# A change to a kernel

A Trainium2 kernel in Tile. Each change is traced through the code before it is run; then its result is given, and at the end why.

## The inputs

From the reference program:

~~~python
D_MODEL = 1024
BATCH = 1
SEQ = 1024
DEPTH = 1
GRID_W = 64
N_HEADS = 8
HEAD_DIM = 64
ATTN_WIDTH = N_HEADS * HEAD_DIM
CONV_WIDTH = D_MODEL // 2
CONV_K = 3
WIN_ROWS_MAX = 8
WIN_COLS = 16
Q_COL_BLOCK = 16
KEY_COL_SPAN = 32
D_FF = 4 * D_MODEL
EPS = 1e-6
NEG_INF = -1e30
PROJ_SPLITS = [ATTN_WIDTH, ATTN_WIDTH, ATTN_WIDTH, CONV_WIDTH, CONV_WIDTH, CONV_WIDTH, D_MODEL]
PROJ_WIDTH = 3 * ATTN_WIDTH + 3 * CONV_WIDTH + 2 * D_MODEL
kernel_name = "hybrid_natten2d_shortconv_gated_encoder"
_drawn_inputs = setup_inputs
def setup_inputs(seed: int = 0) -> dict:
    key = jax.random.key(seed)
    ks = jax.random.split(key, 16)
    f32 = jnp.float32
    def nrm(k, shape, scale):
        return jax.random.normal(k, shape, f32) * scale
    return {
        "x": nrm(ks[0], (BATCH, SEQ, D_MODEL), 1.0),
        "norm1_g": 1.0 + nrm(ks[1], (DEPTH, D_MODEL), 0.02),
        "w_in": nrm(ks[2], (DEPTH, D_MODEL, PROJ_WIDTH), D_MODEL ** -0.5),
        "q_norm_g": 1.0 + nrm(ks[3], (DEPTH, HEAD_DIM), 0.02),
        "k_norm_g": 1.0 + nrm(ks[4], (DEPTH, HEAD_DIM), 0.02),
        "rpb": nrm(ks[5], (DEPTH, N_HEADS, 2 * WIN_ROWS_MAX - 1, 2 * WIN_COLS - 1), 0.5),
        "conv_w": nrm(ks[6], (DEPTH, CONV_K, CONV_WIDTH), CONV_K ** -0.5),
        "w_attn_branch": nrm(ks[7], (DEPTH, ATTN_WIDTH, D_MODEL), ATTN_WIDTH ** -0.5),
        "w_conv_branch": nrm(ks[8], (DEPTH, CONV_WIDTH, D_MODEL), CONV_WIDTH ** -0.5),
        "w_o": nrm(ks[9], (DEPTH, D_MODEL, D_MODEL), D_MODEL ** -0.5),
        "norm2_g": 1.0 + nrm(ks[10], (DEPTH, D_MODEL), 0.02),
        "w_mlp_in": nrm(ks[11], (DEPTH, D_MODEL, D_FF), D_MODEL ** -0.5),
        "w_mlp_out": nrm(ks[12], (DEPTH, D_FF, D_MODEL), D_FF ** -0.5),
    }
def setup_inputs(seed=0):
    import zlib
    import numpy as np
    out = dict(_drawn_inputs(seed))
    spreads = {}
    factors = {'norm1_g': 2.842, 'q_norm_g': 22.906, 'k_norm_g': 28.354, 'norm2_g': 12.19, 'rpb': 34.065}
    for name, (base, spread) in spreads.items():
        noise = np.random.default_rng([zlib.crc32(name.encode()), seed]).standard_normal(out[name].shape)
        drawn = base * np.exp(spread * noise) if base else spread * noise
        out[name] = __import__('jax').numpy.asarray(drawn.astype(out[name].dtype))
    for name, factor in factors.items():
        out[name] = (out[name] * factor).astype(out[name].dtype)
    return out
~~~

## The kernel

This version passes the check below. Parts that the changes do not touch are left out, as marked.

~~~python
from contextlib import ExitStack
from itertools import islice
import numpy as np
import concourse.bass as bass
import concourse.tile as tile
from concourse import mybir
from concourse._compat import with_exitstack
F32 = mybir.dt.float32
F16 = mybir.dt.float16
BF16 = mybir.dt.bfloat16
I32 = mybir.dt.int32
AF = mybir.ActivationFunctionType
OP = mybir.AluOpType
AX = mybir.AxisListType.X
D = 1024
S = 1024
H = 8
HD = 64
FF = 4096
EPS = 1e-6
NEG = -1e30
EXP = 0x7F800000
def plan():
    def block(w, groups, per=2, tiles=8, first=0):
        return [(w, first + k, per, groups) for k in range(0, tiles, per)]
# ... lines 26 to 41 left out
def encoder_block(ctx: ExitStack, tc: tile.TileContext, x, weights, cols, gqk, rel, masks, out):
    nc = tc.nc
    V, A, G, T, SP = nc.vector, nc.scalar, nc.gpsimd, nc.tensor, nc.sync
    base = ctx.enter_context(tc.tile_pool(name="base", bufs=1))
    rawp = ctx.enter_context(tc.tile_pool(name="rawp", bufs=5))
    wsp = ctx.enter_context(tc.tile_pool(name="wsp", bufs=2))
    dram = ctx.enter_context(tc.tile_pool(name="dram", bufs=1, space=bass.MemoryType.DRAM))
    psum = ctx.enter_context(tc.tile_pool(name="psum", bufs=2, space=bass.MemoryType.PSUM))
    ctx.enter_context(tc.manual_schedule())
    banks = {"d": 3, "s": 3, "o": 2}
    def bank(tag):
        return psum.tile([128, 512], F32, name="ps_" + tag, tag=tag, bufs=banks[tag])
    def bank16(tag):
        return psum.tile([128, 1024], F16, name="ps16_" + tag, tag=tag, bufs=banks[tag])
    rc = [0]
    def anybank():
        rc[0] += 1
        return bank("dsodsods"[rc[0] % 8])
    sc = base.tile([128, 512], F32, name="sc")
    sci = sc.bitcast(I32)
    area = {"keep": [0, 0, 144], "prep": [144, 144, 240], "tmp": [240, 240, 512]}
    def cols_of(kind, n):
        a = area[kind]
        if a[1] + n > a[2]:
            assert kind != "keep"
            a[1] = a[0]
        a[1] += n
        return slice(a[1] - n, a[1])
    def keep(n=1):
        return cols_of("keep", n)
    def tmp(n=1):
        return cols_of("tmp", n)
    def at(c, i, n=1):
        return slice(c.start + i, c.start + i + n)
    def mul(a, b, out=None):
        out = out or tmp(a.stop - a.start)
        V.tensor_tensor(sc[:, out], sc[:, a], sc[:, b], op=OP.mult)
        return out
    def pow2(mx, top, s, inv, floor=True, more=0):
        if floor:
            V.tensor_scalar(sc[:, mx], sc[:, mx], 1e-30, None, op0=OP.max)
            yield
        V.tensor_scalar(sci[:, inv], sci[:, mx], EXP, None, op0=OP.bitwise_and)
        yield
        V.tensor_scalar(sci[:, s], sci[:, inv], -1.0, float((254 + top) << 23), op0=OP.mult, op1=OP.add)
        V.tensor_scalar(sci[:, inv], sci[:, inv], 1.0, float(-(top + more) * (1 << 23)), op0=OP.mult, op1=OP.add)
        yield
    fg, bg = [], []
    WAIT = "w"
    def advance(g):
        try:
            return next(g) or True
        except StopIteration:
            return False
    def step(n=1):
        for _ in range(n):
            for g in list(fg):
                if not advance(g):
                    fg.remove(g)
    def tick(n=1):
        for _ in range(n):
            i = 0
            while i < len(bg):
                r = advance(bg[i])
                if not r:
                    bg.pop(i)
                elif r == WAIT and side[0]:
                    i += 1
                else:
                    break
    def drain():
        while fg:
            step()
    def flush():
        forced[0] = True
        while bg:
            tick()
            step()
        forced[0] = False
    late, units, forced, side = [], [0], [False], [False]
    work = [0]
    def apart(mark, n=3, of=units):
        while of[0] < mark + n and not forced[0]:
            yield WAIT
    def built(*chs):
        forced[0] = True
        while not all(ch.split for ch in chs):
            tick()
            step()
        forced[0] = False
    ones, turn = base.tile([128, 132], BF16, name="ones"), [0]
    V.memset(ones, 1.0)
    def ones_col():
        turn[0] = (turn[0] + 1) % 4
        return ones[:, 128 + turn[0]:129 + turn[0]]
    def all_sum(a, out, bk, floor, lag=1):
        T.matmul(bk[:, 0:1], ones[:, 0:128], a, start=True, stop=True)
        yield
        yield from apart(units[0], lag)
        V.tensor_scalar(sc[:, out], bk[:, 0:1], floor, None, op0=OP.max)
        yield
# ... lines 143 to 155 left out
    def settle():
        while late:
            late.pop(0)()
    wpool = {"ws": wsp}
    loads, loaded, done, vhome = [], [0], [0], []
    def load_into(t, ch, p):
        m = ch.widths[p][0] * ch.widths[p][1]
        SP.dma_start(t, bass.AP(tensor=weights.tensor, offset=weights.offset + ch.offs[p], ap=[[m, 128], [1, m]]))
    def load_upto(n):
        while loaded[0] < min(n, len(loads)):
            ch, p = loads[loaded[0]]
            loaded[0] += 1
            t = rawp.tile([128, 1024], F32, name="raw")
            load_into(t[:, :ch.widths[p][0] * ch.widths[p][1]], ch, p)
            ch.raw.append(t)
    class Chunk:
        def __init__(self, kind, widths, tag, rows, half, more):
            self.kind, self.bank = kind, {"V": "o", "Q": "o", "K": "s", "C": "d"}.get(kind)
            self.tag, self.rows, self.widths, self.more = tag, rows, widths, more
            self.offs = []
            self.raw, self.ready, self.half, self.pool = [], more > 0, half, () if half is None else (1,)
            self.split = False
        def prep(self):
# ... lines 179 to 183 left out
            if self.kind in "QKCG":
                self.parts = wsp.tile([128, 2, tot], F16, name="w16_ws", tag="ws")
# ... lines 186 to 194 left out
                yield from apart(units[0], 2 if self.kind == "Q" else 3)
                yield from all_sum(c, b, bank(self.bank) if self.bank else anybank(), 1e-36)
                yield from pow2_half(b, 14, s, self.inv, more=self.more)
            else:
# ... lines 199 to 204 left out
            if self.half is not None:
                if not self.half:
                    vhome.append(wsp.tile([128, 2, 2, tot], F16, name="w16_v", tag="ws"))
                self.parts = vhome[0][:, self.half]
            elif self.kind not in "QKCG":
                self.parts = wpool[self.tag].tile([128, 2, tot], F16, name="w16_" + self.tag, tag=self.tag)
# ... lines 211 to 217 left out
            for it in todo + [None]:
# ... lines 219 to 229 left out
                if it:
                    p, parts, f = it
                    if p in self.pool:
                        scaled[p] = w1p.tile([128, 1024], F32, name="scaled", bufs=1)
# ... lines 234 to 242 left out
        def largest(self, rm, a, b):
# ... lines 244 to 258 left out
            if self.kind != "V":
                yield from apart(units[0], 3 if self.kind != "O" else 1 + (self is cO[1]))
            yield from all_sum(c, b, bank(self.bank) if self.bank else anybank(), 1e-30, self.kind != "V")
    def push(*chunks):
        for ch in chunks:
            bg.append(ch.prep())
# ... lines 265 to 269 left out
    for (kind, j), pieces in plan():
# ... lines 271 to 274 left out
        for p, (k, w) in enumerate(ch.widths):
            ch.offs.append(offset)
            if kind != "X" and (kind, j) != ("1", 0):
                loads.append((ch, p))
            offset += 128 * k * w
# ... lines 280 to 283 left out
    cQ, cK = chunks["Q", 0], chunks["K", 0]
    cG.bank = cA[0].bank = cB[0].bank = "d"
    pqk, pln = ExitStack(), ExitStack()
    wqk = pqk.enter_context(tc.tile_pool(name="pqk", bufs=2, side="right"))
    w1p = pln.enter_context(tc.tile_pool(name="pln", bufs=2, side="right"))
    xt = base.tile([128, 8, D], F32, name="xt", tag="Q")
    u16 = base.tile([128, 4, 2, D], F16, name="u16", tag="K")
    def load_x(b):
        SP.dma_start(xt[:, b], x[b * 128:(b + 1) * 128, :])
    gq = wqk.tile([128, 2, HD], F32, name="gq", bufs=1)
# ... lines 294 to 308 left out
    idi = w1p.tile([128, 128], I32, name="idi", bufs=1)
    ident = w1p.tile([128, 128], F16, name="ident", bufs=1)
    G.iota(idi, pattern=[[1, 128]], base=0, channel_multiplier=-1)
    V.tensor_scalar(ident, idi, 0.0, None, op0=OP.is_equal)
    UT = base.tile([128, 2, 8, S], F16, name="uT", tag="U")
    VT = base.tile([128, 8, 2, 512], F16, name="vT", tag="V")
    def gain(g, top, s, inv):
        m = tmp()
        V.tensor_reduce(sc[:, m], g, axis=AX, op=OP.max, apply_absolute_value=True)
        yield
        V.tensor_scalar(sc[:, m], sc[:, m], 2.0 ** -20, None, op0=OP.max)
        yield
        yield from pow2(m, top, s, inv, floor=False)
# ... lines 322 to 335 left out
    def pow2_half(ss, top, s, inv, more=0):
        V.tensor_scalar(sci[:, ss], sci[:, ss], EXP, None, op0=OP.bitwise_and)
        yield
        V.tensor_scalar(sci[:, ss], sci[:, ss], 1.0, float(1 << 23), op0=OP.mult, op1=OP.add)
        yield
        V.tensor_scalar(sci[:, ss], sci[:, ss], 1, EXP, op0=OP.logical_shift_right, op1=OP.bitwise_and)
        yield
        V.tensor_scalar(sci[:, s], sci[:, ss], -1.0, float((190 + top) << 23), op0=OP.mult, op1=OP.add)
        V.tensor_scalar(sci[:, inv], sci[:, ss], 1.0, float((64 - top - more) << 23), op0=OP.mult, op1=OP.add)
        yield
    def norm(xin, sq, u, y):
        ss = tmp()
        A.activation(sq, xin, AF.Square, accum_out=sc[:, ss])
        yield
        yield from rstd(ss, D, y, 9)
        A.activation(u[:, 0], xin, AF.Copy, scale=sc[:, y])
        yield
        V.scalar_tensor_tensor(u[:, 1], xin, sc[:, y], u[:, 0], op0=OP.mult, op1=OP.subtract)
    def ln_trans(u16, b, dst):
        for s in range(2):
            pt = bank16("o")
            for k in range(8):
                T.transpose(pt[:, k * 128:(k + 1) * 128], u16[:, s, k * 128:(k + 1) * 128], ident)
            o = dst[:, s, :, b * 128:(b + 1) * 128]
            i = pt.rearrange("p (k t) -> p k t", k=8)
            if s == 0:
                A.activation(o, i, AF.Copy)
            else:
                V.tensor_copy(o, i)
    def ln_turn(u16, b, dst):
        SP.dma_start_transpose(dst[:, :, :, b * 128:(b + 1) * 128].rearrange("p s k t -> p (s k) t"),
                               u16.rearrange("p s k -> p (s k)"))
    PASSES = ((0, 0), (0, 1), (1, 0))
    def group(ps, pairs):
        return [(ps, l, r, i == 0, i == len(pairs) - 1) for i, (l, r) in enumerate(pairs)]
    def tok_mms(ps, act, b, ch, nk, w, c, n=512):
        return group(ps, [(act(sa, k)[:, b * 128:(b + 1) * 128], ch.parts[:, sw, k * w + c:k * w + c + n])
                          for k in range(nk) for sa, sw in PASSES])
    def ch_mms(ps, act, half, ch, nk, w, c):
        return group(ps, [(ch.parts[:, sw, k * w + c:k * w + c + 128], act(sa, k)[:, half * 512:half * 512 + 512])
                          for k in range(nk) for sw, sa in PASSES])
    actU = lambda s, k: UT[:, s, k]
    sgq, isgq = keep(), keep()
    sq = w1p.tile([128, D], F32, name="sq", bufs=1)
    ys = keep(8)
    ln = [norm(xt[:, b], sq, u16[:, b % 4], at(ys, b)) for b in range(8)]
    GS = dram.tile([128, 4, 4, 2, 512], F16, name="gs")
    turned, formed = [0], [0]
    SFORM = (6, 8, 10, 12)
    def sforms():
        for n, start in enumerate(SFORM):
# ... lines 387 to 392 left out
            f = wqk.tile([128, 4, 512], F32, name="sform", bufs=1)
            v = wqk.tile([128, 4, 2, 512], F16, name="s16", bufs=2)
# ... lines 395 to 402 left out
    def sform_store(n, v):
        yield from apart(units[0], 1)
        SP.dma_start(GS[:, n], v)
        formed[0] = n + 1
    def ln_step(b, n=1):
        for _ in range(n):
            advance(ln[b])
    def qk_gain():
        g = gq[:, 0]
        V.tensor_tensor(g, g, gq[:, 1], op=OP.mult)
        yield
        yield from gain(g, 11, sgq, isgq)
    def v_unit(b, j, steps, ticks):
        ps = bank("ds"[b % 2])
        n, c = (512, 0) if j is None else (256, 256 * j)
        def post():
            hi, lo = (VT[:, b, s, c:c + n] for s in range(2))
            A.activation(hi, ps[:, :n], AF.Copy, scale=2.0 ** -20)
            V.scalar_tensor_tensor(lo, ps[:, :n], 2.0 ** -20, hi, op0=OP.mult, op1=OP.subtract)
        w = vhome[0] if j is None else vhome[0][:, j]
        unit(group(ps[:, :n], [(UT[:, sa, k, b * 128:(b + 1) * 128], w[..., sw, k * 256:(k + 1) * 256])
                               for k in range(8) for sa, sw in PASSES]), post, steps, ticks)
# ... lines 425 to 454 left out
    for p in range(11):
# ... lines 456 to 462 left out
        for q in (p,) if p < 6 else (2 * p - 6, 2 * p - 5):
            c = q // 2 + 3
            if c < 8 and q % 2 == 0:
                ln_step(c, 2)
                ln_turn(u16[:, c % 4], c, UT)
# ... lines 468 to 472 left out
    def bias_load(p):
        t = wbias.tile([128, 2, 3, 128], F32, name="bias")
        SP.dma_start(t.rearrange("p e b k -> p (e b k)"), rel[p])
        m = wbias.tile([128, 2, 384], F32, name="biasm")
        return t, m
    def bias_make(t, m, e):
        te = t[:, e].rearrange("p b k -> p (b k)")
        V.scalar_tensor_tensor(te, te, sc[:, cinv], mk[:, 0], op0=OP.mult, op1=OP.add)
        G.tensor_tensor(m[:, e], te, mk[:, 1], op=OP.add)
    def qk_vec(ps, inv, kind, res):
        qs = wqk.tile([128, 512], F32, name="qs", bufs=3)
        sq = wqk.tile([128, 512], F32, name="sq", bufs=1)
# ... lines 485 to 500 left out
        t = wqk.tile([128, 8, 2, r, HD], F16, name=kind + "16", tag="q16")
# ... lines 502 to 508 left out
    def finish_qk(n):
        kind, b = todo[n]
        while not q16[n]:
            step()
        dst = QD.rearrange("p a e w t -> p (a e w) t") if kind == "q" else KD
        SP.dma_start_transpose(dst[:, :, b * 128:(b + 1) * 128], q16.pop(n)[0].rearrange("p h w r d -> p (h w r d)"))
    for n, (kind, b) in enumerate(todo):
        ch = cQ if kind == "q" else cK
        if b == 0:
            push(cK if kind == "q" else cConv[0])
        ps = bank("do"[n % 2])
        q16[n] = []
        def post(ps=ps, kind=kind, n=n, ch=ch):
            fg.append(qk_vec(ps, ch.inv, kind, q16[n]))
        unit(tok_mms(ps, actU, b, ch, 8, 512, 0), post, 4, 3)
        if n == 3:
            forced[0] = True
            while formed[0] < 4:
                step()
            forced[0] = False
            QD = base.tile([128, 4, 2, 2, S], F16, name="qD", tag="Q")
            KD = base.tile([128, 8, S], F16, name="kD", tag="K")
            pln.close()
            base2 = ctx.enter_context(tc.tile_pool(name="base2", bufs=1))
            BT = base2.tile([128, 2, 4, S], F16, name="bT", tag="B")
            pbias = ExitStack()
            wbias = pbias.enter_context(tc.tile_pool(name="pbias", bufs=2))
            mk = wbias.tile([128, 2, 384], BF16, name="mk", bufs=1)
            SP.dma_start(mk, masks)
            cneg, cinv = keep(), keep()
            V.tensor_scalar(sc[:, cneg], sc[:, isgq], -(2.0 ** -15), None, op0=OP.mult)
            V.tensor_scalar(sc[:, cinv], sc[:, sgq], 2.0 ** 15, None, op0=OP.mult)
            bias = {0: bias_load(0)}
        if n >= 3:
            finish_qk(n - 3)
        if n in (5, 6):
            bias_make(*bias[0], n - 5)
        if b == 7:
            flush()
    settle()
    conv_ready = {}
    def conv_start(j):
        ch = cConv[j]
        ch.cwj = cols_of("prep", 3)
        V.tensor_scalar(sc[:, ch.cwj], sc[:, at(consts, 8 + 3 * j, 3)], sc[:, ch.inv], None, op0=OP.mult)
    conv_start(0)
    push(cConv[1])
    first = [bank("o"), bank("o")]
    for half in range(2):
        unit(ch_mms(first[half], actU, half, cConv[0], 8, 384, 0), None, 8, 4)
        finish_qk(13 + half)
    while not q16[15]:
        step()
    settle()
    finish_qk(15)
    settle()
    drain()
    pqk.close()
    p2 = ExitStack()
    w2p = p2.enter_context(tc.tile_pool(name="p2", bufs=2))
    def perm(t, half=None):
        v = t.rearrange("p (r b c) -> p b r c", r=16, b=8)
        return v if half is None else v[:, 4 * half:4 * half + 4]
    def conv_post(j, g, half, ps, d):
        ch = cConv[j]
        p3 = ps.rearrange("p (b r c) -> p b r c", b=4, r=16)
        if g == 0:
            if half == 0:
                d["z"] = w2p.tile([128, S + 2], F32, name="z", bufs=1)
                G.memset(d["z"][:, 0:1], 0.0)
                G.memset(d["z"][:, S + 1:S + 2], 0.0)
            A.activation(perm(d["z"][:, 1:S + 1], half), p3, AF.Copy, scale=sc[:, ch.inv])
            return
        if g == 1:
            zn = perm(d["z"][:, 1:S + 1], half)
            V.tensor_tensor(zn, p3, zn, op=OP.mult)
            if half == 1:
                d["cv"] = w2p.tile([128, S], F32, name="cv", bufs=1)
                conv_tail.append(conv_taps(ch, d))
            return
        while not d.get("taps"):
            yield
        cv = d["cv"]
        V.tensor_tensor(perm(cv, half), p3, perm(cv, half), op=OP.mult)
        if half == 1:
            conv_tail.append(conv_split(j, cv))
    def conv_taps(ch, d):
        z, cv, c = d["z"], d["cv"], ch.cwj
        A.activation(cv, z[:, 0:S], AF.Copy, scale=sc[:, at(c, 0)])
        yield
        yield
        V.scalar_tensor_tensor(cv, z[:, 1:S + 1], sc[:, at(c, 1)], cv, op0=OP.mult, op1=OP.add)
        yield
        G.tensor_scalar(z[:, 2:], z[:, 2:], sc[:, at(c, 2)], 1.0, op0=OP.mult, op1=OP.mult)
        yield
        for c in range(0, S, 256):
            G.tensor_tensor(cv[:, c:c + 256], cv[:, c:c + 256], z[:, c + 2:c + 258], op=OP.add)
        yield
        d["taps"] = True
    def conv_split(j, cv):
        ch = cConv[j]
        m, s, inv = tmp(), tmp(), tmp()
        A.activation(BT[:, 1, j].bitcast(BF16), cv, AF.Square, accum_out=sc[:, m])
        yield
        V.tensor_scalar(sc[:, m], sc[:, m], 1e-36, None, op0=OP.max)
        yield
        yield from pow2_half(m, 14, s, inv)
        mul(inv, ch.inv, at(rowsB, j))
        G.tensor_scalar(cv, cv, sc[:, s], 1.0, op0=OP.mult, op1=OP.mult)
        yield
        bh, bl = (BT[:, w, j].rearrange("p (b r c) -> p b r c", b=8, r=16) for w in range(2))
        A.activation(bh, perm(cv), AF.Copy)
        yield
        pv = perm(cv)
        for b in range(0, 8, 2):
            G.tensor_tensor(bl[:, b:b + 2], pv[:, b:b + 2], bh[:, b:b + 2], op=OP.subtract)
    def conv_mms(first):
        for j in range(4):
            if j:
                flush()
                conv_start(j)
            if 0 < j < 3:
                push(cConv[j + 1])
            elif j == 3:
                side[0] = True
                push(cG, cA[0], cB[0])
            d = {}
            for g in range(3):
                for half in range(2):
                    if j == 0 and g == 0:
                        ps = first[half]
                    else:
                        ps = bank("d")
                        yield from ch_mms(ps, actU, half, cConv[j], 8, 384, 128 * g)
                    conv_q.append(conv_post(j, g, half, ps, d))
    conv_q, conv_live, conv_tail = [], [], []
    for k in range(4):
        V.tensor_scalar(sc[:, at(rowsA, k)], sc[:, cV[k // 2].inv], 2.0 ** 20, None, op0=OP.mult)
    for ch in cA:
        ch.ready = True
    def conv_step(n):
        conv_live.extend(conv_q)
        conv_q.clear()
        while conv_live and not advance(conv_live[0]):
            conv_live.pop(0)
        for _ in range(n):
            if conv_tail and not advance(conv_tail[0]):
                conv_tail.pop(0)
    steps = [(p, i, e) for p in range(4) for i in range(8) for e in range(2)]
    N = len(steps)
    st, obank = {}, {}
    def rng(i):
        lo, hi = max(i - 1, 0), min(i + 1, 7)
        return lo, hi - lo + 1
    def at_qk(s):
        p, i, e = steps[s]
        lo, nb = rng(i)
        ps = bank("s")
        for w in range(2):
            T.matmul(ps[:, :nb * 128], QD[:, p, e, w, i * 128:(i + 1) * 128],
                     KD[:, 2 * p + e, lo * 128:(lo + nb) * 128], start=w == 0, stop=w == 1)
        st[s] = {"ps": ps, "n": nb * 128}
    def at_max(s):
        p, i, e = steps[s]
        d = st[s]
        t, m = bias[p]
        if 0 < i < 7:
            bm = m[:, e]
        else:
            bm = (t[:, e, 1:3] if i == 0 else t[:, e, 0:2]).rearrange("p b k -> p (b k)")
        z = d["z"] = w2p.tile([128, 384], F32, name="sz", bufs=5)
        d["mx"] = tmp()
        V.tensor_tensor_reduce(z[:, :d["n"]], d["ps"][:, :d["n"]], bm, sc[:, cneg], 3.0e38, OP.add, OP.min,
                               accum_out=sc[:, d["mx"]])
    def at_exp(s):
        d = st[s]
        if s % 2 == 0:
            d["sums"] = tmp(2)
        d["sm"] = at(st[s - s % 2]["sums"], s % 2)
        z = d["z"][:, :d["n"]]
        A.activation(z, z, AF.Exp, scale=-1.0, bias=sc[:, d["mx"]], accum_out=sc[:, d["sm"]])
    def at_recip(s):
        r = tmp(2)
        V.reciprocal(sc[:, r], sc[:, st[s]["sums"]])
        V.tensor_scalar(sc[:, r], sc[:, r], 2.0 ** 14, None, op0=OP.mult)
        st[s]["r"], st[s + 1]["r"] = at(r, 0), at(r, 1)
    def at_hi(s):
        d = st[s]
        n, e = d["n"], s % 2
        P = d["P"] = w2p.tile([128, 1536], F16, name="P16", bufs=3) if e == 0 else st[s - 1]["P"]
        d["hi"], d["lo"] = (P[:, (2 * e + w) * n:(2 * e + w + 1) * n] for w in range(2))
        A.activation(d["hi"], d["z"][:, :n], AF.Copy, scale=sc[:, d["r"]])
    def at_lo(s):
        d = st[s]
        V.scalar_tensor_tensor(d["lo"], d["z"][:, :d["n"]], sc[:, d["r"]], d["hi"], op0=OP.mult, op1=OP.subtract)
    def at_turn(s):
        d = st[s]
        PT = d["PT"] = w2p.tile([128, 12, 128], F16, name="PT", bufs=4)
        SP.dma_start_transpose(PT[:, :4 * d["n"] // 128], d["P"][:, :4 * d["n"]])
    def at_pv(s):
        p, i, _ = steps[s]
        lo, nb = rng(i)
        if i % 4 == 0:
            obank[p] = bank("o")
        O = obank[p]
        seq = [(k, sp, sv) for k in range(nb) for sp, sv in PASSES]
        for n, (k, sp, sv) in enumerate(seq):
            for e in range(2):
                hd = (2 * p + e) * HD
                T.matmul(O[64 * e:64 * e + 64, (i % 4) * 128:(i % 4 + 1) * 128],
                         VT[:, lo + k, sv, hd:hd + HD], st[s]["PT"][:, (2 * e + sp) * nb + k],
                         start=n == 0, stop=n == len(seq) - 1)
        for e in range(2):
            del st[s + e]
    def at_out(s):
        p, i, _ = steps[s]
        if i % 4 == 3:
            O = obank[p]
            half = slice((i // 4) * 512, (i // 4 + 1) * 512)
            hi, lo_ = QD[:, p, 0, 0, half], QD[:, p, 0, 1, half]
            A.activation(hi, O, AF.Copy, scale=2.0 ** -14)
            V.scalar_tensor_tensor(lo_, O, 2.0 ** -14, hi, op0=OP.mult, op1=OP.subtract)
    conv = conv_mms(first)
    def emit(n):
        for ps, l, r, a, b in islice(conv, n):
            T.matmul(ps, l, r, start=a, stop=b)
    for k in range(N + 13):
        p, w = k // 16, k % 16
        if p < 3 and w == 3:
            bias[p + 1] = bias_load(p + 1)
        if p < 3 and w in (9, 11):
            bias_make(*bias[p + 1], (w - 9) // 2)
        ok = lambda d: 0 <= k - d < N
        if ok(0):
            at_qk(k)
        emit(4)
        if ok(1):
            at_max(k - 1)
        if ok(4):
            at_hi(k - 4)
        if k % 2 and ok(3):
            at_recip(k - 3)
        if ok(5):
            at_lo(k - 5)
        if k % 2 == 0 and ok(6):
            at_turn(k - 6)
        if ok(1):
            at_exp(k - 1)
        units[0] += 1
        conv_step(1)
        tick(1)
        emit(4 if k % 8 == 0 else 3)
        if k % 2 == 1 and ok(11):
            at_pv(k - 11)
        if k % 2 == 0 and ok(12):
            at_out(k - 12)
    emit(1000)
    while conv_live or conv_tail or conv_q:
        conv_step(1)
    for ch in cB:
        ch.ready = True
    built(cG)
    p2.close()
    pbias.close()
    p3 = ExitStack()
    wpool["wa"] = wpool["wb"] = p3.enter_context(tc.tile_pool(name="wab", bufs=2))
    w3p = p3.enter_context(tc.tile_pool(name="p3", bufs=2))
    M = (base.tile([128, 8, S], F16, name="mH", tag="K"), base.tile([128, 8, S], F16, name="mL", tag="V"))
    actA = lambda s, k: QD[:, k, 0, s]
    actB = lambda s, k: BT[:, s, k]
    s4T = w3p.tile([128, 2, 4, 512], F16, name="s4T", bufs=1)
    free = lambda o: (lambda s: QD[:, o + s, 1].rearrange("p w t -> p (w t)").rearrange("p (k t) -> p k t", k=4))
    FORM = [lambda s: UT[:, s, 0:4, 0:512], lambda s: UT[:, s, 4:8, 0:512], lambda s: UT[:, s, 0:4, 512:1024],
            lambda s: UT[:, s, 4:8, 512:1024], free(0), free(2), lambda s: s4T[:, s]]
    actS = lambda f, s, k: FORM[f](s)[:, k]
    def turn_s(i, f):
        for n in range(4):
            for s in range(2):
                SP.dma_start_transpose(FORM[f](s)[:, :, 128 * n:128 * n + 128], GS[:, n, i, s])
    for i, f in ((1, 4), (2, 5), (3, 6)):
        turn_s(i, f)
    def sum_of(sm):
        b, a = cols_of("prep", 1), ones_col()
        V.tensor_reduce(sc[:, b], sc[:, sm], axis=AX, op=OP.add)
        V.tensor_copy(a, sc[:, b])
        return a, work[0]
    def scale_of(am, more, n=3):
        a, mark = am
        yield from apart(mark, n * 6144, work)
        b, s, inv = cols_of("prep", 1), cols_of("prep", 1), keep()
        yield from all_sum(a, b, anybank(), 1e-36)
        yield from pow2_half(b, 14, s, inv, more)
        return s, inv
    def rows_scaled(ch, g):
        for i in range(2):
            while len(ch.raw) <= i:
                yield WAIT
            for k in range(4):
                v = ch.raw[i].rearrange("p (n k c) -> p k n c", n=2, k=4)[:, k]
                A.activation(v, v, AF.Copy, scale=sc[:, at(g, 4 * i + k)])
            yield
    def forms_sum(ch, t, gap):
        sm = cols_of("prep", 2)
        for i in range(2):
            while len(ch.raw) <= i:
                yield WAIT
            A.activation(t[:, 2:4].rearrange("p a c -> p (a c)"), ch.raw[i], AF.Square, accum_out=sc[:, at(sm, i)])
            yield
        ch.r = [ch.raw[i].rearrange("p (n m) -> p n m", n=2) for i in range(2)]
        (w11, w12), (w21, w22) = ([r[:, 0], r[:, 1]] for r in ch.r)
        for o, a, b in ((0, w11, w12), (1, w12, w22), (2, t[:, 0], w22), (3, t[:, 2], w21)):
            G.tensor_tensor(t[:, o], a, b, op=OP.add)
        yield from apart(work[0], gap * 6144, work)
        ch.sum = sum_of(sm)
        yield
    def parts(todo, s, then):
        prev = None
        for n, it in enumerate(todo + [None]):
            if prev:
                o, w = prev
                V.scalar_tensor_tensor(o(1), w, sc[:, s], o(0), op0=OP.mult, op1=OP.subtract)
                then(n - 1)
            if it:
                o, w = it
                A.activation(o(0), w, AF.Copy, scale=sc[:, s])
            prev = it
            yield
    def forms_split(ch, t, s, P):
        def then(n):
            if n == 1 and ch is not c1[0]:
                done[0] += 2
                load_upto(done[0] + 5)
        r = ch.r
        todo = [(0, 1, r[0][:, 0:1]), (1, 3, r[1]), (3, 5, t[:, 0:2]), (5, 7, t[:, 2:4])]
        yield from parts([((lambda i, a=a, b=b: P[:, a:b, i]), w) for a, b, w in todo], s, then)
    def prep_s(n):
        ch = cS[n]
        t = w3p.tile([128, 4, 512], F32, name="gsum", bufs=1)
        yield from rows_scaled(ch, g1)
        yield from forms_sum(ch, t, 2)
        s, ch.inv = yield from scale_of(ch.sum, 9, 2)
        while done[0] < ch.first:
            yield WAIT
        ch.P = wsp.tile([128, 7, 2, 512], F16, name="w16_s", tag="ws")
        yield from forms_split(ch, t, s, ch.P)
        ch.split = True
    SEVEN = {1: (0, 0), 6: (4, 5), 5: (2, 3), 4: (3, 6), 2: (1, 1), 7: (5, 4), 3: (6, 2)}
    def seven(P, act, c0, c1, posts, steps, ticks, order=(1, 6, 5, 4, 2, 7, 3)):
        ps = {}
        at_w = P if callable(P) else lambda w, i, k: P[:, w, i, k * 128:k * 128 + 128]
        for i in order:
            f, w = SEVEN[i]
            ps[i] = anybank()[:, c0:c1]
            post = posts.get(i)
            unit(group(ps[i], [(at_w(w, sw, k), act(f, sa, k)[:, c0:c1])
                               for k in range(4) for sw, sa in PASSES]),
                 post and (lambda post=post: post(ps)), steps, ticks)
    def m_split(n, m, s):
        A.activation(M[0][:, n], m, AF.Copy, scale=sc[:, s])
        yield
        V.scalar_tensor_tensor(M[1][:, n], m, sc[:, s], M[0][:, n], op0=OP.mult, op1=OP.subtract)
    def m_done(n, m):
        mx, s = tmp(), tmp()
        V.tensor_reduce(sc[:, mx], m, axis=AX, op=OP.max, apply_absolute_value=True)
        yield
        yield from pow2(mx, 14, s, at(rowsM, n))
        yield from m_split(n, m, s)
    def gate_units(n, tail=None):
        sg = w3p.tile([128, 4, 512], F32, name="sg")
        z = [sg[:, i] for i in range(4)]
        if n == 0:
            for g in range(2):
                for half in range(2):
                    ps = anybank()
                    unit(ch_mms(ps, actU, half, cG, 8, 256, 128 * g),
                         lambda ps=ps, g=g, half=half: A.activation(z[2 * half + g], ps, AF.Sigmoid,
                                                                    scale=sc[:, cG.inv]), 3, 4)
            return sg
        def post7(ps):
            V.tensor_tensor(z[2], ps[7], z[1], op=OP.add)
            V.tensor_tensor(z[1], ps[5], z[1], op=OP.subtract)
            V.tensor_tensor(z[3], ps[5], z[2], op=OP.subtract)
            V.tensor_tensor(z[2], ps[4], z[2], op=OP.add)
            if tail:
                A.activation(sg[:, 2:], sg[:, 2:], AF.Sigmoid, scale=sc[:, cS[n].inv])
                tail(sg, 1)
        def post3(ps):
            V.tensor_tensor(z[1], ps[3], z[1], op=OP.add)
            c = 2 if tail else 4
            A.activation(sg[:, :c], sg[:, :c], AF.Sigmoid, scale=sc[:, cS[n].inv])
            if tail:
                tail(sg, 0)
        seven(cS[n].P, actS, 0, 512, {
            1: lambda ps: A.activation(z[0], ps[1], AF.Copy),
            6: lambda ps: V.tensor_tensor(z[1], ps[6], z[0], op=OP.add),
            2: lambda ps: V.tensor_tensor(z[0], ps[2], z[0], op=OP.add),
            7: post7, 3: post3}, 2, 4 if n < 7 else 6, (1, 6, 2, 4, 5, 7, 3))
        return sg
    def branch_units(n, post):
        j, cc = n // 2, (n % 2) * 128
        for g, act, ch in ((0, actA, cA[j]), (1, actB, cB[j])):
            built(ch)
            for half in range(2):
                ps = anybank()
                unit(ch_mms(ps, act, half, ch, 4, 256, cc),
                     lambda ps=ps, g=g, half=half, ch=ch: post(g, half, ps, sc[:, ch.inv]), 2, 4)
    for n in range(8):
        built(cG if n == 0 else cS[n])
        if n < 7:
            bg.append(prep_s(n + 1))
        m = w3p.tile([128, 2, 512], F32, name="m", bufs=1)
        mf = m.rearrange("p a t -> p (a t)")
        if n < 7:
            sg = gate_units(n)
            if n in (1, 3, 5):
                push(cA[n // 2 + 1], cB[n // 2 + 1])
            if n == 0:
                turn_s(0, 2)
            def post(g, half, ps, iv, sg=sg, m=m):
                t = sg[:, 2 * half + g]
                V.scalar_tensor_tensor(t, ps, iv, t, op0=OP.mult, op1=OP.mult)
                if g == 1:
                    V.tensor_tensor(m[:, half], sg[:, 2 * half], t, op=OP.add)
            branch_units(n, post)
            late.append(lambda n=n, mf=mf: fg.append(m_done(n, mf)))
        else:
            push(cO[0])
            tick(4)
            y = w3p.tile([128, 4, 512], F32, name="gsum", bufs=1)
            branch_units(n, lambda g, half, ps, iv: A.activation(y[:, 2 * half + g], ps, AF.Copy, scale=iv))
            settle()
            drain()
            s7 = tmp()
            def bound():
                mm, m2, mx = tmp(4), tmp(2), tmp()
                V.tensor_reduce(sc[:, mm], y, axis=AX, op=OP.max, apply_absolute_value=True)
                yield
                V.tensor_tensor(sc[:, m2], sc[:, mm.start:mm.start + 4:2], sc[:, mm.start + 1:mm.start + 4:2],
                                op=OP.add)
                V.tensor_reduce(sc[:, mx], sc[:, m2], axis=AX, op=OP.max)
                yield from pow2(mx, 14, s7, at(rowsM, 7))
                for ch in cO:
                    ch.ready = True
            fg.append(bound())
            def last(sg, half):
                o = slice(2 * half, 2 * half + 2)
                V.tensor_tensor(sg[:, o], sg[:, o], y[:, o], op=OP.mult)
                V.tensor_tensor(m[:, half], sg[:, 2 * half], sg[:, 2 * half + 1], op=OP.add)
                t = slice(512 * half, 512 * half + 512)
                A.activation(M[0][:, 7, t], m[:, half], AF.Copy, scale=sc[:, s7])
                V.scalar_tensor_tensor(M[1][:, 7, t], m[:, half], sc[:, s7], M[0][:, 7, t],
                                       op0=OP.mult, op1=OP.subtract)
            gate_units(7, last)
            u2T = base.tile([128, 4, 2, 4, 512], F16, name="u2T", tag="U")
            c1[0].raw = [u2T[:, 3, i].rearrange("p k t -> p (k t)").bitcast(F32) for i in range(2)]
            for i in range(2):
                load_into(c1[0].raw[i], c1[0], i)
            X1 = base.tile([128, 8, D], F32, name="x1", tag="Q")
# ... lines 967 to 974 left out
    w4p = p4.enter_context(tc.tile_pool(name="p4", bufs=2))
    U2 = (u2T,
          w4p.tile([128, 3, 2, 4, 512], F16, name="u2x", bufs=1))
    HS = [dram.tile([128, 7, 4, 512], F32, name=f"hs{s}") for s in range(4)]
    actM = lambda s, k: M[s][:, k]
    actU2 = lambda f, s, k: U2[f // 4][:, f % 4, s, k]
    def sums(f, sub):
        z = [f[:, i] for i in range(7)]
        for o, a, b, op in ((5, 0, 2, OP.subtract), (2, 2, 3, OP.subtract), (4, 2, 0, OP.subtract), (6, 1, 4, OP.add)):
            sub.tensor_tensor(z[o], z[a], z[b], op=op)
            yield
    pair_done, fv, halves, last_done = [0], [], {}, []
    def squares(n, ss, blocks=(0, 1), c=slice(0, D)):
        a = (c.stop - c.start) // 128
        for i in blocks:
            A.activation(SQJ[:, :a], X1[:, n + 4 * i, c].rearrange("p (a t) -> p a t", a=a), AF.Square,
                         accum_out=sc[:, at(ss, i)])
        yield
    def last_block(i):
# ... lines 994 to 998 left out
        if i == 0:
            fv.append((base.tile([128, 7, 512], F32, name="form", tag="V"),
                       wsp.tile([128, 7, 2, 512], F16, name="v16", tag="ws")))
# ... lines 1002 to 1005 left out
    def pair(n):
# ... lines 1007 to 1011 left out
        else:
# ... lines 1013 to 1017 left out
            if not n:
                fv.append((w4p.tile([128, 7, 512], F32, name="form", tag="as"),
                           w4p.tile([128, 7, 2, 512], F16, name="v16", tag="as")))
# ... lines 1021 to 1038 left out
    TAGS = ((base2, "B"), (base, "K"), (base, "V"))
    tsum = {}
    def gate(i):
        while pe_done[0] < i - 2 or (i == 2 and pair_done[0] < 4):
            yield
    def need(i):
        while i not in ready:
            assert bg
            forced[0] = True
            tick()
            step()
        forced[0] = False
    P1 = {}
    def sums1(q):
        ch = c1[q]
        if q == 0:
            tsum[0] = U2[1][:, 2].rearrange("p s k t -> p (s k t)").bitcast(F32).rearrange("p (i c) -> p i c", i=4)
        elif q % 2 == 0:
            while q == 2 and pair_done[0] < 4:
                yield
            t = wsp.tile([128, 2, 4, 512], F32, name="tsum", tag="ws")
            for i in range(2):
                tsum[q + i] = t[:, i]
        yield from rows_scaled(ch, g2)
        yield from forms_sum(ch, tsum[q], 3 if q else 0)
    def prep1(q):
        ch = c1[q]
        s, ch.inv = yield from scale_of(ch.sum, 9, 1)
        yield from gate(q)
        pool, tag = TAGS[q % 3]
        P = P1[q] = pool.tile([128, 7, 2, 512], F16, name="w16_1", tag=tag)
        yield from forms_split(ch, tsum[q], s, P)
        ready.add(q)
        if 1 < q < 15:
            yield from sums1(q + 1)
    SQJ = U2[1][:, 0, :, :, 384:512].rearrange("p s k t -> p (s k) t").bitcast(BF16)
    m_free = [False]
    def prep_m():
# ... lines 1077 to 1089 left out
        last = w4p.tile([128, 2, 512], F16, name="t4", bufs=1)
        def place(f, n=1):
            if f == 6:
                return lambda i: last[:, i].rearrange("p (k c) -> p k c", k=4)
            k, c = 4 * (f // 3), 128 * (f % 3)
            return lambda i: M[0][:, k:k + 4, 512 * i + c:512 * i + c + 128]
        def form(w):
            return w.rearrange("p (k c) -> p k c", k=4)
        def then(n):
            if n < 4:
                o, a, b = ((w11, w11, w12), (w12, w12, w22), (w22, w22, w11), (w21, w21, w22))[n]
                V.tensor_tensor(o, a, b, op=OP.add)
# ... lines 1102 to 1110 left out
    def proj(b, half, post=None, mms=None):
        ps = anybank()
        def fin():
            o = X1[:, b, 512 * half:512 * half + 512]
            V.scalar_tensor_tensor(o, ps, sc[:, cO[half].inv], o, op0=OP.mult, op1=OP.add)
            if post:
                post()
        mm = tok_mms(ps, actM, b, cO[half], 8, 512, 0)
        if mms is None:
            unit(mm, fin, 6, 8 if half else 4)
        else:
            mms.append((mm, fin))
    def wait(n):
        for _ in range(n):
            yield
    def first1():
        yield from sums1(0)
        yield from prep1(0)
# ... lines 1129 to 1172 left out
    def quad(q, c0=0, c1=512):
        need(q)
        if c0 == 0:
# ... lines 1176 to 1178 left out
            AS[q] = w4p.tile([128, 7, 512], F32, name="as", tag="as")
        ps = {}
        z = [AS[q][:, i, c0:c1] for i in range(7)]
        def post6(ps):
            V.tensor_tensor(z[5], ps[6], z[4], op=OP.add)
            if c0:
                post5(ps)
        def post5(ps):
            V.tensor_tensor(z[1], ps[5], z[5], op=OP.subtract)
        def post7(ps):
            V.tensor_tensor(z[6], ps[7], z[5], op=OP.add)
            V.tensor_tensor(z[2], ps[4], z[6], op=OP.add)
            V.tensor_tensor(z[3], ps[5], z[6], op=OP.subtract)
        def post3(ps):
            V.tensor_tensor(z[1], ps[3], z[1], op=OP.add)
            if c1 == 512:
                fg.append(h_done(q))
# ... lines 1196 to 1200 left out
    def whole(q):
        quad(q)
        pe_done[0] = q + 1
# ... lines 1204 to 1217 left out
    def w2x_load(s):
        pool = later["pool"] if s == 1 else wsp
        X2[s] = pool.tile([128, 4, 1024], F32, name="w2x", tag="w2x" if s == 1 else "ws", bufs=1 if s == 1 else 2)
        for i in range(4):
            load_into(X2[s][:, i], c2x[s], i)
    def h_load(n):
        s, f = n // 7, ORDER[n % 7][0]
        later["h", n] = later["hf"][:, n % 4]
        SP.dma_start(later["h", n], HS[s][:, f])
    ORDER = ((0, "w11"), (4, "t2"), (1, "w21"), (5, "t3"), (2, "t1"), (3, "t4"), (6, "w22"))
    def prep2(s):
# ... lines 1229 to 1235 left out
        if s == 0:
            yield from gate(16)
            OPS[16] = TAGS[16 % 3][0].tile([128, 2, 2, 2048], F16, name="ops", tag=TAGS[16 % 3][1])
# ... lines 1239 to 1254 left out
        if s == 0:
            yield from gate(17)
            P = OPS[17] = TAGS[17 % 3][0].tile([128, 2, 2, 2048], F16, name="ops", tag=TAGS[17 % 3][1])
# ... lines 1258 to 1264 left out
        for o, (f, name) in enumerate(ORDER):
# ... lines 1266 to 1269 left out
            if n > 1:
                OPS[i] = pool.tile([128, 2, 2, 2048], F16, name="ops", tag=tag)
            P = OPS[i]
# ... lines 1273 to 1308 left out
    def first2():
        h0 = wsp.tile([128, 2, 4, 512], F32, name="h0", tag="ws")
        w2x_load(0)
        later["h", 0] = h0[:, 0]
        SP.dma_start(h0[:, 0], HS[0][:, 0])
        later["t2"] = lambda: h0[:, 1].rearrange("p (a k) t -> p a (k t)", a=2)
        yield from wait(12)
# ... lines 1316 to 1319 left out
    later["hf"] = base.tile([128, 4, 4, 512], F32, name="hf", tag="U")
# ... lines 1321 to 1327 left out
    w5p = later["pool"] = p5.enter_context(tc.tile_pool(name="p5", bufs=1, reuse_waits="tile"))
    acc = {i: w5p.tile([128, 4, 512], F32, name=f"acc{i}") for i in (1, 6, 7)}
    t2 = w5p.tile([128, 2, 1024], F32, name="t2")
    later["t2"] = lambda: t2
    later["junk"] = w5p.tile([128, 2048], BF16, name="junk")
    combined = set()
    PLACE = {2: ((0, 0),), 4: ((4, 512), (0, 512)), 5: ((4, 0),), 6: ((0, 512),)}
    SUM = {0: 1, 1: 6, 3: 7}
# ... lines 1336 to 1351 left out
    for n in range(28):
        s, o = n // 7, n % 7
        need(16 + n)
        P = OPS.pop(16 + n)
        inv = c2[s].inv
        for j in range(4):
            bk = anybank()
            for c, m in ((0, 256), (256, 256)) if n == 27 and j == 3 else ((0, 512),):
                ps = bk[:, c:c + m]
                def post(ps=ps, j=j, o=o, s=s, c=c, m=m, inv=inv):
# ... lines 1362 to 1370 left out
                    before = {2: 0, 4: 3, 5: 3, 6: 1}[o]
                    while s == 3 and (j, before) not in combined:
                        step()
                    for b, d in PLACE[o]:
# ... lines 1375 to 1399 left out
def kernel(x, norm1_g, w_in, q_norm_g, k_norm_g, rpb, conv_w, w_attn_branch, w_conv_branch, w_o,
# ... lines 1401 to 1428 left out
    args = {k[3:]: nc.dram_tensor(k, v.shape, mybir.dt.from_np(v.dtype), kind="ExternalInput").ap()
            for k, v in arrays.items()}
    args["out"] = nc.dram_tensor("out_y", (S, D), F32, kind="ExternalOutput").ap()
# ... lines 1432 to 1437 left out
~~~

## The check

Each version is built for the chip and then run in the instruction-level simulator with its race detector on. The run must end, and the outputs must be finite and agree with the reference within bounds. A version can fail by a data race, a semaphore race, a deadlock, NaN or inf, wrong values, a read of memory that it has not written, or a refusal by the build. The simulator fills memory that was never written with NaN and refuses most reads of bytes that still belong to an earlier tile. Tile gives a tile its slot at its first write; tiles of one tag take their slots in the order in which the code first writes them, while other ready work may be reordered; a deadlock over slots is found when the kernel is built.

## Change 1, to the kernel above

~~~diff
--- before.py
+++ after.py
@@ -732,7 +732,7 @@
     def emit(n):
         for ps, l, r, a, b in islice(conv, n):
             T.matmul(ps, l, r, start=a, stop=b)
-    for k in range(N + 13):
+    for k in range(N + 15):
         p, w = k // 16, k % 16
         if p < 3 and w == 3:
             bias[p + 1] = bias_load(p + 1)
@@ -760,8 +760,8 @@
         emit(4 if k % 8 == 0 else 3)
         if k % 2 == 1 and ok(11):
             at_pv(k - 11)
-        if k % 2 == 0 and ok(12):
-            at_out(k - 12)
+        if k % 2 == 0 and ok(14):
+            at_out(k - 14)
     emit(1000)
     while conv_live or conv_tail or conv_q:
         conv_step(1)
~~~

### Trace

1. The diff, hunk by hunk.
 - Hunk 1: `for k in range(N + 13)` becomes `range(N + 15)`. With N = 64, k now runs 0..78 instead of 0..76. It touches the calls per trip: `emit`, `conv_step`, `tick`, `units[0]`.
 - Hunk 2: `at_out(k - 12)` becomes `at_out(k - 14)`, with guard `ok(14)`. It touches `obank[p]`, PSUM tag "o" (2 bufs), and the writes into `QD[:, p, 0, 0:2, half]`.

2. Loop bound. `steps` has 4*8*2 = 64 entries. The last step that `at_out` acts on is s = 62 (p=3, i=7), now met at k = 76. Its last `at_pv` is at k = 73, so all its input has been issued. The old range already reached 76; trips 77 and 78 are new.
 - In those trips `ok(11)` gives s = 66 at k = 77, and `ok(14)` gives s = 64 at k = 78; both are rejected by `0 <= k - d < N`. The other `ok` guards reject as well.
 - `p < 3` is false for k//16 = 4, so no bias is loaded.

3. Do the two extra trips disturb the convolution stream? `conv` holds 4*6*24 = 576 matmuls. At 7 or 8 per trip it is exhausted before k = 77, and `islice` on an exhausted generator yields nothing. `conv_step(1)` and `tick(1)` only advance pending work earlier than the following `while` loop and `built(cG)` would. `units[0]` grows by 2, which can only release an `apart` wait sooner. Hunk 1 by itself shows no fault in the printed lines.

4. Does `at_out` still have its state two trips later? `at_pv` ends with `del st[s + e]`, but `at_out` reads only `steps[s]` and `obank[p]`, so no KeyError arises.

5. Does the later write to QD meet a reader? For p=0 the last `at_qk` reading `QD[:, 0, ...]` is s = 15 at k = 15. The first real `at_out` moves from k = 18 to k = 20. A later write is no nearer that read, and the readers through `actA` come after the loop. This closes.

6. Which bank does `obank[p]` name when `at_out` runs? `at_pv` does `if i % 4 == 0: obank[p] = bank("o")`, so one key serves both halves of p. First trips for p = 0:
 - k = 11: s = 0, i = 0, `obank[0]` = bank X. Columns 0:128 are written.
 - k = 13, 15, 17: i = 1, 2, 3 write columns 128:512 of X.
 - Old code, k = 18: `at_out(6)`, i = 3, reads X whole.
 - k = 19: s = 8, i = 4, `obank[0]` = bank Y. Columns 0:128 of Y are written.
 - New code, k = 20: `at_out(6)`, i = 3, fetches `O = obank[0]`, which is now Y.

 The old distance of 12 placed the read between 17 and 19; the distance of 14 places it after the rebinding.

7. What does that read touch? `A.activation(hi, O, AF.Copy, scale=2.0 ** -14)` takes all 512 columns of Y. Only `(i % 4) * 128` = 0..127 have been written, by i = 4 for e = 0 and e = 1. Columns 128:512 are written at k = 21, 23 and 25, which the code issues after this read. Tile orders a read against writes already traced, so those later matmuls become its successors, not its producers.

8. What lies in those columns of Y? Tag "o" has two slots, used just before by `first = [bank("o"), bank("o")]` and earlier by the layer-norm and projection banks. X and Y are the next two "o" tiles, so Y sits on a slot whose bytes belong to the earlier tile `first[1]`. Its columns 128:512 are unwritten under Y's name. The simulator refuses such a read. The `scalar_tensor_tensor` into `lo_` repeats it on VectorE.

9. Could slots block first? X has its last use in the matmuls of k = 17, since nothing reads it any more, and can be released. Y's slot was freed when `conv_post` consumed `first[1]` in the early trips. The p=1 bank at k = 27 needs X's slot only. No cycle appears.

10. Middle and last trips. For p = 1, i = 3 is s = 22, read at k = 36, while `at_pv` rebinds at k = 35; the same fault recurs for p = 2 and 3. The i = 7 case: s = 14 is read at k = 28, and k = 27 binds `obank[1]`, a different key, so that half reads the correct bank. Its slot stays held, and p = 1 takes the other slot.

11. Weighing. Hunk 1 is harmless. Hunk 2 makes the first-half evacuation of every p read the second half's bank with three quarters unwritten. This follows from Python binding order and is certain on every schedule. Even if the read were allowed, attention values would be wrong, but the refused read comes first. The forecast is a read of bytes never written in their tile, at k = 20.

Verdict before the run: it reads memory that it has not written, or goes out of bounds (chance of passing: 1 in 100).

### Result

The version read memory that it had not written, or went out of bounds.

~~~text
RuntimeError: Attempt to read data for psum tensor ps_o_2038 (id: 69) accessed memory that's potentially conflicting with
  - ps_o_1463 (line 53, id: 40)
~~~

## Trying a fix

Steps 6 to 8 already hold the fault: `ps_o_2038` (id 69) is the second-half bank fetched too early, and `ps_o_1463` (id 40), made at line 53, is likely `first[1]`. The repair must give each half its own key, keeping the distance of 14.

~~~diff
--- before.py
+++ after.py
@@ -710,6 +710,6 @@
         lo, nb = rng(i)
         if i % 4 == 0:
-            obank[p] = bank("o")
-        O = obank[p]
+            obank[p, i // 4] = bank("o")
+        O = obank[p, i // 4]
         seq = [(k, sp, sv) for k in range(nb) for sp, sv in PASSES]
         for n, (k, sp, sv) in enumerate(seq):
@@ -724,5 +724,5 @@
         p, i, _ = steps[s]
         if i % 4 == 3:
-            O = obank[p]
+            O = obank[p, i // 4]
             half = slice((i // 4) * 512, (i // 4 + 1) * 512)
             hi, lo_ = QD[:, p, 0, 0, half], QD[:, p, 0, 1, half]
~~~

At k = 20 the read now takes the bank filled at k = 11 to 17. The new risk is slots: two "o" banks are live at k = 19 and 20, but the third is first written at k = 27, after the read at 20, and the fourth at 35, after the read at 28. Two slots suffice for every p. Left-out preparation code under the two extra ticks leaves a small doubt. Chance of passing: 94 in 100.

The patched version passed the check.

The run confirms that one key per half, at the distance of 14, passes the check; the patched version was not run on a chip. It cures the fault: the reader gets the bank that was filled for its half. It adds no wait of its own and gives up no part of the change. The two hunks need each other by the code: with only one of them, the producer and the reader would use different keys, and the lookup would raise a `KeyError`. The try's "must give each half its own key" is too strict. Any form that hands the reader the bank filled for its own half would also serve, but no other form was run.

## Why change 1 failed

The deciding rule is the check's stated refusal of a read of bytes that still belong to an earlier tile. In the passing kernel the distance of 12 protected these lines: it put the read before the key was bound again.

A chip would be harmed (not run). By the code, the first-half result is never evacuated, and its place in `QD` gets one quarter of the next half plus old PSUM contents. That is wrong data, beyond the check's objection.

The trace in hindsight. The forecast before the run was right, by the right cause. Step 6 decided it by setting the rebinding beside the moved read; steps 7 and 8 led to the refusal.

Step 3 is false in "`conv` holds 4*6*24 = 576 matmuls": the two j=0, g=0 groups are issued earlier through `first` and are not yielded, so 22*24 = 528 remain. At 57 per eight trips they end at k=73, before the two new trips, so its conclusion stands.

Step 8's naming of `first[1]` is an inference from tag order; the message confirms an earlier "o" tile but does not say which. The failing run settles that the build completes, as step 9 expected. It does not test the later repeats in step 10. The patched version keeps both hunks of the change, and its pass bears out that neither the two extra trips nor the two slots were at fault.

To carry over. When a consumer is moved later in a software pipeline, find every Python dictionary entry or shared variable it looks up and check on which trip the producer rebinds it. Here one key served two PSUM banks, so a delay of two trips crossed the rebinding even though enough slots existed.
